# A change to a kernel

A Trainium2 kernel in Tile. Each change is traced through the code before it is run; then its result is given, and at the end why.

## The inputs

From the reference program:

~~~python
D_MODEL = 1024
BATCH = 1
SEQ = 2048
DEPTH = 1
DEC_BATCH = 8
DEC_SEQ = 16
PAST_LEN = 2048
CHUNK = 64
N_META = 16
A_HEADS = 8
A_HEAD_DIM = 64
A_WIDTH = A_HEADS * A_HEAD_DIM
A_DECAY_LORA = 64
A_AAA_LORA = 64
A_GATE_LORA = 128
A_COLS = 3 * A_WIDTH + A_DECAY_LORA + A_AAA_LORA + A_GATE_LORA
B_HEADS = 4
B_HEAD_DIM = 128
B_WIDTH = B_HEADS * B_HEAD_DIM
B_CONV = 4
B_COLS = 4 * B_WIDTH + 2 * B_HEADS
D_MIX = A_WIDTH + B_WIDTH
D_IN = A_COLS + B_COLS
D_FF = 2816
FFN_CONV = 3
RMS_EPS = 1e-6
GN_EPS = 64e-5
kernel_name = "hymba_rwkv7_mlstm_convffn_stream_step"
_first_inputs = setup_inputs
_narrow_inputs = setup_inputs
~~~

The reference program's inputs, by name, type and shape:

~~~text
x_prompt: float32 [1, 2048, 1024]
x_sample: float32 [8, 16, 1024]
state_rwkv_shift: float32 [1, 8, 1792]
state_rwkv_wkv: float32 [1, 8, 8, 64, 64]
state_mlstm_conv: float32 [1, 8, 3, 1024]
state_mlstm_C: float32 [1, 8, 4, 128, 128]
state_mlstm_n: float32 [1, 8, 4, 128]
state_mlstm_m: float32 [1, 8, 4]
state_ffn_conv: float32 [1, 8, 2, 2816]
meta_tokens: float32 [16, 1024]
norm_mix: float32 [1, 1024]
w_in: float32 [1, 1024, 3848]
a_mu: float32 [1, 1792]
a_w0: float32 [1, 512]
a_w2: float32 [1, 64, 512]
a_a0: float32 [1, 512]
a_a2: float32 [1, 64, 512]
a_g2: float32 [1, 128, 512]
a_k_k: float32 [1, 512]
a_k_a: float32 [1, 512]
a_r_k: float32 [1, 512]
a_ln_w: float32 [1, 512]
a_ln_b: float32 [1, 512]
b_conv_w: float32 [1, 4, 1024]
b_conv_b: float32 [1, 1024]
b_i_bias: float32 [1, 4]
b_f_bias: float32 [1, 4]
b_hn_w: float32 [1, 512]
w_out: float32 [1, 1024, 1024]
norm_ffn: float32 [1, 1024]
w_up: float32 [1, 1024, 5632]
ffn_conv_w: float32 [1, 3, 2816]
ffn_conv_b: float32 [1, 2816]
w_down: float32 [1, 2816, 1024]
norm_final: float32 [1024]
~~~

## The kernel

This version passes the check below. Parts that the changes do not touch are left out, as marked.

~~~python
import math
from contextlib import ExitStack
import numpy as np
import concourse.bass as bass
import concourse.tile as tile
from concourse import mybir
from concourse._compat import with_exitstack
F32 = mybir.dt.float32
F32R = mybir.dt.float32r
AF = mybir.ActivationFunctionType
ALU = mybir.AluOpType
PSUM = bass.MemoryType.PSUM
DRAM = bass.MemoryType.DRAM
D = 1024
KD = D // 128
NS, LS = 8, 16
NSAMP = NS * LS
NMETA = 16
SEQ = 2048
NT = NSAMP + NMETA + SEQ
PAD = 48
N0 = 272
NW = 384
SEGS = [(0, N0)] + [(N0 + i * NW, NW) for i in range(5)]
GROUPS = [[0, 1], [2, 3], [4, 5]]
FF = 2816
NFF = FF // 128
CHUNKS = [(0, 5), (5, 10), (10, 14), (14, 18), (18, 22)]
EPS = 1e-6
GN_EPS = 64e-5
NEG = -1.0e30
DK = 128 ** -0.5
CDEC = -0.5 * math.exp(-0.5)
def staggered(segs):
    if len(segs) == 1:
        return [(d, segs[0]) for d in range(KD)]
    a, b = segs
    out = []
    for d in range(KD + 2):
        if d < KD:
            out.append((d, a))
        if d >= 2:
            out.append((d - 2, b))
    return out
PAR = {}
# ... lines 46 to 50 left out
NPAR = _o
# ... lines 52 to 58 left out
    st, inc = (s[:, None] < t[None]), (s[:, None] <= t[None])
# ... lines 60 to 83 left out
CONST, COFF = consts()
@with_exitstack
def trunk_kernel(ctx: ExitStack, tc: tile.TileContext, A):
    nc = tc.nc
    V, S, G, T = nc.vector, nc.scalar, nc.gpsimd, nc.tensor
    cp = ctx.enter_context(tc.tile_pool(name="cp", bufs=1))
    dr = ctx.enter_context(tc.tile_pool(name="dr", bufs=1, space=DRAM))
    wp = ctx.enter_context(tc.tile_pool(name="wp", bufs=1))
    big = ctx.enter_context(tc.tile_pool(name="big", bufs=4))
    cst = cp.tile([128, CONST.shape[1]], F32, name="cst")
    nc.sync.dma_start(cst, A["cst"])
    par = cp.tile([128, NPAR], F32, name="par")
    nc.scalar.dma_start(par, A["par"])
    def C(n, rows=128):
        o, w = COFF[n]
        return cst[:rows, o:o + w]
    def PR(n, i, w=1):
        o = PAR[n][0]
        return par[:, o + i:o + i + w]
    mhalf = cp.tile([128, 8], F32, name="mhalf")
    V.memset(mhalf, -0.5)
    ident, id64, blk, one = C("ident"), C("id64"), C("blk"), C("one")
    def derived(n, w, op):
        t = cp.tile([128, w], F32, name="d_" + n)
        op(t)
        return t
    def half(n):
        w = PAR[n][1]
        return derived(n, w, lambda t: V.tensor_scalar(t, PR(n, 0, w), 0.5, None, op0=ALU.mult))
# ... lines 113 to 115 left out
    yd = [dr.tile([128, KD, n], F32, name=f"yd{s}") for s, (_, n) in enumerate(SEGS)]
    def f32(ap):
        return ap.bitcast(F32)
    def mmd(out, lhsT, rhs, start=True, stop=True):
        for h in (0, 64):
            T.matmul(out[h:h + 64], lhsT[h:h + 64], rhs[h:h + 64], start=start, stop=stop)
    def gemm(ps, pairs):
        n = len(pairs)
        for i, (wh, wl, xh, xl) in enumerate(pairs):
            T.matmul(ps, wh, xh, start=(i == 0), stop=False)
            T.matmul(ps, wh, xl, start=False, stop=False)
            T.matmul(ps, wl, xh, start=False, stop=(i == n - 1))
    def tok_tiles(n):
        return [(o, min(128, n - o)) for o in range(0, n, 128)]
    def rs_bcast(ps, ss, rs, n):
        G.tensor_scalar(rs, ss, 1.0 / D, EPS, op0=ALU.mult, op1=ALU.add)
        G.tensor_tensor(rs, rs, mhalf[:, :3], op=ALU.pow)
        for i, (o, r) in enumerate(tok_tiles(n)):
            T.matmul(ps[:, o:o + r], rs[:r, i:i + 1].to_broadcast([r, 128]), ident[:r, :r], start=True, stop=True)
    def split_acts(name, n, src=None, scale=None):
        hi, lo = (big.tile([128, KD, NW], F32R, name=name + x, tag="big") for x in ("hi", "lo"))
        for k0 in range(0, KD, 2):
            raw = wp.tile([128, 2, NW], F32, name="xraw", tag="xraw", bufs=2)
            if src is not None:
                nc.sync.dma_start(raw[:, :, :n], src[:, k0:k0 + 2])
            if scale is not None:
                for j in range(2):
                    scale(raw[:, j, :n], k0 + j)
            S.copy(hi[:, k0:k0 + 2, :n], raw[:, :, :n])
            V.tensor_tensor(lo[:, k0:k0 + 2, :n], raw[:, :, :n], f32(hi[:, k0:k0 + 2, :n]), op=ALU.subtract)
        return hi, lo
    def load_w(src):
        nk = src.shape[1]
        raw = wp.tile([128, KD, 128], F32, name="wraw", tag="wraw", bufs=2)
        nc.sync.dma_start(raw[:, :nk], src)
        hi = wp.tile([128, KD, 128], F32R, name="whi", tag="w", bufs=6)
        lo = wp.tile([128, KD, 128], F32R, name="wlo", tag="w", bufs=6)
        S.copy(hi[:, :nk], raw[:, :nk])
        V.tensor_tensor(lo[:, :nk], raw[:, :nk], f32(hi[:, :nk]), op=ALU.subtract)
        return hi, lo
    with ExitStack() as p1:
        pool = lambda n, b, **k: p1.enter_context(tc.tile_pool(name=n, bufs=b, **k))
        kp = pool("kp", 1)
        ep = pool("ep", 1)
        sp = pool("sp", 2)
        stp = pool("stp", 2)
        ps = pool("ps", 1, space=PSUM)
        def pt(tag, shape=(128, 512), bufs=None):
            b = {"gm": 2, "a": 2, "iv": 1, "ch": 2, "y": 1}[tag]
            return ps.tile(list(shape), F32, name="ps_" + tag, tag=tag, bufs=b)
        lw2 = kp.tile([128, 2, 512], F32, name="lw2")
        nc.sync.dma_start(lw2, A["lora"])
        shs = kp.tile([128, 14, 8], F32, name="shs")
        nc.sync.dma_start(shs, A["st_shift"])
        cvs = kp.tile([128, 8, 8, 3], F32, name="cvs")
        nc.sync.dma_start(cvs, A["st_conv"])
        ns0 = kp.tile([128, 4, 8], F32, name="ns0")
        nc.sync.dma_start(ns0, A["st_n"])
        gb = kp.tile([4, 10], F32, name="gb")
        nc.sync.dma_start(gb, A["gb"])
        so_sh = kp.tile([128, 14, 9], F32, name="so_sh")
        so_cv = kp.tile([128, 8, 9, 3], F32, name="so_cv")
        so_m = kp.tile([4, 9], F32, name="so_m")
        h_sh = kp.tile([128, 14], F32, name="h_sh")
        h_cv = kp.tile([128, 8, 3], F32, name="h_cv")
        mp = kp.tile([4, 1], F32, name="mp")
        V.memset(mp, 0.0)
        s0 = [big.tile([128, KD * NW], F32, name=f"s0{i}", tag="big") for i in range(2)]
# ... lines 184 to 190 left out
        zrow = kp.tile([4, 1], F32, name="zrow")
        V.memset(zrow, 0.0)
        stk = kp.tile([128, NW], F32, name="stk")
        V.memset(stk, 0.0)
        Z = []
        CN = []
        for u in range(4):
            z = stp.tile([128, 64], F32, name=f"z{u}")
            V.memset(z, 0.0)
            Z.append(z)
            cn = stp.tile([128, 132], F32, name=f"cn{u}")
            V.memset(cn, 0.0)
            CN.append(cn)
        def build_h(s):
            c0, n = SEGS[s]
            tt = tok_tiles(n)
            ss = sp.tile([128, 3], F32, name="ss")
            rs = sp.tile([128, 3], F32, name="rs")
            if n % 128:
                G.memset(ss, 1.0)
            for i, (o, r) in enumerate(tt):
                xt = wp.tile([128, D], F32, name="xt", tag="wraw", bufs=2)
                nc.sync.dma_start(xt[:r], A["x"][c0 + o:c0 + o + r])
                S.activation(xt[:r], xt[:r], AF.Square, accum_out=ss[:r, i:i + 1])
            rb = pt("a")
            rs_bcast(rb, ss, rs, n)
            return split_acts("h", n, A["xT"][:, :, c0:c0 + n], lambda r, k: V.scalar_tensor_tensor(
                r, r, PR("nm", k), rb[:, :n], op0=ALU.mult, op1=ALU.mult))
        def proj(w, h, s):
            n = SEGS[s][1]
            p = pt("gm")
            gemm(p[:, :n], [(w[0][:, k], w[1][:, k], h[0][:, k, :n], h[1][:, k, :n]) for k in range(KD)])
            return p
        def et(tag, w=NW, bufs=2):
            return ep.tile([128, w], F32, name=tag, tag=tag, bufs=bufs)
        def mcols(s):
            return 320 if s == 0 else NW
        def shifted(w, h, s, ct, out):
            n = SEGS[s][1]
            p = proj(w, h, s)
            pb = et("pb", 388, 2)
            last = s == len(SEGS) - 1
            parts = []
            if s == 0:
                sm = pb[:, :136].rearrange("p (s t) -> p s t", t=17)
                V.memset(pb[:, 136:136 + 49], 0.0)
                S.copy(sm[:, :, 1:17], p[:, :128].rearrange("p (s t) -> p s t", t=16))
                S.copy(pb[:, 185:329], p[:, 128:N0])
                G.tensor_copy(sm[:, :, 0:1], shs[:, ct, :].rearrange("p (s o) -> p s o", o=1))
                G.tensor_copy(so_sh[:, ct, 0:8].rearrange("p (s o) -> p s o", o=1), sm[:, :, 16:17])
# ... lines 241 to 243 left out
            else:
                S.copy(pb[:, 1:1 + n], p[:, :n])
                G.tensor_copy(pb[:, 0:1], h_sh[:, ct:ct + 1])
                dst = so_sh[:, ct, 8:9] if last else h_sh[:, ct:ct + 1]
                G.tensor_copy(dst, pb[:, n:n + 1])
                parts = [(pb[:, 1:1 + n], pb[:, 0:n], out[:, :n])]
            for cur, prev, o in parts:
                G.tensor_tensor(o, prev, cur, op=ALU.subtract)
                V.scalar_tensor_tensor(o, o, PR("mu", ct), cur, op0=ALU.mult, op1=ALU.add)
        def eparts(s):
            return [(0, 8, 16, 0), (128, 3, 64, 136)] if s == 0 else [(0, 6, 64, 0)]
        def gates(w, h, s):
            n, m = SEGS[s][1], mcols(s)
            p = proj(w, h, s)
            li, lf, b, ga, gB = (et(t, NW, 1)[0:4] for t in ("th", "ta", "cs", "bf", "yn"))
            ng = ep.tile([4, NW], F32, name="g_ng", tag="g_ng", bufs=2)
            blks = [(0, 8, 16), (128, 3, 64)] if s == 0 else [(0, 3, 128)]
            if s == 0:
                cols = [((0, 128), (0, 128)), ((128, N0), (176, 320))]
                V.memset(li[:, 128:176], NEG)
            else:
                cols = [((0, n), (0, n))]
            for (a0, a1), (b0, b1) in cols:
                S.activation(li[:, b0:b1], p[0:4, a0:a1], AF.Identity, bias=gb[:, 0:1])
                S.activation(lf[:, b0:b1], p[32:36, a0:a1], AF.Identity, bias=gb[:, 1:2])
                S.activation(ga[:, b0:b1], lf[:, b0:b1], AF.Abs)
                S.activation(ga[:, b0:b1], ga[:, b0:b1], AF.Exp, scale=-1.0)
                S.activation(ga[:, b0:b1], ga[:, b0:b1], AF.Ln, bias=1.0)
                V.scalar_tensor_tensor(lf[:, b0:b1], lf[:, b0:b1], 0.0, ga[:, b0:b1], op0=ALU.min, op1=ALU.subtract)
            if s == 0:
                V.memset(lf[:, 128:176], 0.0)
            chunks = [(o + i * bl, bl) for o, nb, bl in blks for i in range(nb)]
            for o, bl in chunks:
                V.tensor_tensor_scan(b[:, o:o + bl], one[0:4].to_broadcast([4, bl]), lf[:, o:o + bl], 0.0, op0=ALU.mult, op1=ALU.add)
            V.tensor_tensor(stk[0:4, :m], li[:, :m], b[:, :m], op=ALU.subtract)
            g = stk[0:4]
            for o, bl in chunks:
                V.tensor_tensor_scan(ga[:, o:o + bl], zrow.to_broadcast([4, bl]), g[:, o:o + bl], NEG, op0=ALU.add, op1=ALU.max)
            decs = sp.tile([4, 11], F32, name="decs")
            m0t = sp.tile([4, 4], F32, name="m0t")
            di = 0
            for o, nb, bl in blks:
# ... lines 286 to 291 left out
                else:
                    V.tensor_copy(m0t[:, 0:1], mp)
                    V.tensor_tensor_scan(m0t[:, 1:4], end(ga), end(b), mp, op0=ALU.max, op1=ALU.add)
                    m0 = m0t[:, 0:3]
                    V.tensor_copy(mp, m0t[:, 3:4])
                    if s == len(SEGS) - 1:
                        V.tensor_copy(so_m[:, 8:9], m0t[:, 3:4])
                m0b = m0.unsqueeze(2).to_broadcast([4, nb, bl])
                V.tensor_tensor(w3(ga), w3(ga), m0b, op=ALU.max)
                gl = end(ga)
                V.tensor_tensor(decs[:, di:di + nb], m0, gl, op=ALU.subtract)
                V.tensor_tensor(w3(gB), w3(g), gl.unsqueeze(2).to_broadcast([4, nb, bl]), op=ALU.subtract)
                S.activation(w3(stk[32:36]), w3(gB), AF.Exp)
                V.tensor_tensor(w3(gB), m0b, w3(ga), op=ALU.subtract)
                S.activation(w3(stk[64:68]), w3(gB), AF.Exp)
                di += nb
            S.activation(decs[:, :di], decs[:, :di], AF.Exp)
            V.tensor_tensor(gB[:, :m], b[:, :m], ga[:, :m], op=ALU.add)
            S.activation(stk[96:100, :m], gB[:, :m], AF.Exp, scale=-1.0)
            V.tensor_scalar(ng[:, :m], ga[:, :m], -1.0, None, op0=ALU.mult)
            tm = ep.tile([128, 4, 4, 4], F32, name="g_tm", tag="g_tm", bufs=2)
            for i, (o, L, _) in enumerate(mchunks(s)):
                q = pt("a")
                if L == 128:
                    T.transpose(q[:, :128], stk[:, o:o + L], ident)
                else:
                    T.matmul(q[:L, :128], stk[:, o:o + L], ident, start=True, stop=True)
                q4 = q[:L, :128].rearrange("p (k e) -> p k e", e=32)[:, :, 0:4]
                S.copy(tm[:L, i], q4)
                V.tensor_scalar(tm[:L, i, 1], tm[:L, i, 1], DK, None, op0=ALU.mult)
            q = pt("a")
            dec = ep.tile([128, 4, 11], F32, name="g_dec", tag="g_dec", bufs=2)
            for hh in range(4):
                T.matmul(q[:, hh * 16:hh * 16 + di], ident[0:4, hh:hh + 1].to_broadcast([4, 128]), decs[:, :di], start=True, stop=True)
            S.copy(dec[:, :, :di], q[:, :64].rearrange("p (h e) -> p h e", e=16)[:, :, :di])
            return ng, tm, dec
        def mchunks(s):
            return [(0, 128, 1), (128, 64, 0), (192, 64, 0), (256, 64, 0)] if s == 0 else [(i * 128, 128, 0) for i in range(3)]
        def store_y(u, s, y):
            n = SEGS[s][1]
            if s == 0:
                nc.sync.dma_start(yd[s][:, u, 0:128], y[:, 0:128])
                nc.sync.dma_start(yd[s][:, u, 128:N0], y[:, 176:320])
            else:
                nc.sync.dma_start(yd[s][:, u], y[:, :n])
        def rwkv(u, s, ws, h, lo1, lo2):
            m = mcols(s)
            rm, km, vm = et("rm"), et("km"), et("vm")
            for w, ct, o in ((ws[1], CT_K + u, km), (ws[0], CT_R + u, rm), (ws[2], CT_V + u, vm)):
                shifted(w, h, s, ct, o)
            us = slice(u * 128, (u + 1) * 128)
            pw = pt("gm")
            T.matmul(pw[:, :m], lw2[0:64, 0, us], lo1[0:64, :m], start=True, stop=True)
            th = et("th", NW, 1)
# ... lines 346 to 355 left out
            def ev(t, p, a):
                o, nb, bl, eo = p
                return t[:, eo:eo + nb * (bl + 1)].rearrange("p (b t) -> p b t", t=bl + 1)[:, :, a:a + bl]
            def cv(t, p):
                o, nb, bl, eo = p
                return t[:, o:o + nb * bl].rearrange("p (b t) -> p b t", t=bl)
# ... lines 362 to 372 left out
            pls = sp.tile([128, 11], F32, name="pls", tag="pls", bufs=3)
# ... lines 374 to 379 left out
            V.tensor_scalar(kf[:, :m], ta[:, :m], ka2[:, u:u + 1], ka1[:, u:u + 1], op0=ALU.mult, op1=ALU.add)
            sq = et("sq", NW, 1)
            S.activation(sq[:, :m], km[:, :m], AF.Square, scale=PR("k_k", u))
            kb = ep.tile([128, 2, NW], F32, name="kb", tag="kb", bufs=2)
            ar = ep.tile([128, 2, NW], F32, name="ar", tag="ar", bufs=2)
            kE = cs
            G.tensor_tensor(kE[:, :m], km[:, :m], cs[:, :m], op=ALU.mult)
            for p in parts:
                V.scalar_tensor_tensor(cv(ar[:, 0], p), cv(km, p), PR("k_k", u), ev(e1, p, 0), op0=ALU.mult, op1=ALU.mult)
                G.tensor_tensor(cv(ar[:, 1], p), cv(rm, p), ev(e1, p, 1), op=ALU.mult)
            V.tensor_tensor(kb[:, 0, :m], kE[:, :m], bf[:, :m], op=ALU.mult)
            V.tensor_tensor(kb[:, 1, :m], kE[:, :m], kf[:, :m], op=ALU.mult)
            G.tensor_tensor(kf[:, :m], km[:, :m], kf[:, :m], op=ALU.mult)
            V.scalar_tensor_tensor(rm[:, :m], rm[:, :m], PR("r_k", u), kf[:, :m], op0=ALU.mult, op1=ALU.mult)
            nch = m // 64
            cl = lambda c: slice(c * 64, (c + 1) * 64)
            pq = pt("a")
            for c in range(nch):
                mmd(pq[:, c:c + 1], sq[:, cl(c)], one)
            r2 = sp.tile([128, 6], F32, name="r2")
            V.tensor_scalar(r2[:, :nch], pq[:, :nch], 1e-12, None, op0=ALU.add)
            V.reciprocal(r2[:, :nch], r2[:, :nch])
            py = pt("y", (128, 6, 64))
            if s == 0:
                zs, sz = zs2[u % 2], sz2[u % 2]
                nc.sync.dma_start(zs, A["st_wkv"][u])
                psz = pt("a", (128, 2, 128))
                for q in range(8):
                    mmd(psz[:, :, q * 16:(q + 1) * 16], zs[:, q], ar[:, :, q * 16:(q + 1) * 16])
                S.copy(sz, psz)
            cgroups = [[0, 1], [2, 3], [4]] if s == 0 else [[0, 1], [2, 3], [4, 5]]
            ad = dr.tile([6, 128, 16], F32, name=f"ad{u}_{s}")
            cm = sp.tile([128, 6, 16], F32, name="cm", tag="cm", bufs=1)
            SC, TK, SG = {}, {}, {}
            for cg in cgroups:
                smp = s == 0 and cg[0] == 0
                k = len(cg)
                psS = pt("a", (128, 2, 2, 128))
                for i, c in enumerate(cg):
                    for X in range(2):
                        mmd(psS[:, i, X], kb[:, X, cl(c)], ar[:, :, cl(c)])
                mk = C("msk")[:, 128:256] if smp else C("msk")[:, 0:128]
                sc = sp.tile([128, 2, 320], F32, name="scs", tag="scs", bufs=6)
                for i, c in enumerate(cg):
                    V.scalar_tensor_tensor(sc[:, i, 0:128], psS[:, i, 0], r2[:, c:c + 1], mk, op0=ALU.mult, op1=ALU.mult)
                dg = sp.tile([128, 2, 4, 16], F32, name="dg", tag="dg", bufs=1)
# ... lines 426 to 434 left out
                tk = sp.tile([128, 2, 2, 64], F32, name="tk", tag="tk", bufs=6)
# ... lines 436 to 446 left out
            bt = sp.tile([48, 16, 16], F32, name="bt", tag="bt", bufs=1)
            nc.sync.dma_start(ad[:nch].rearrange("c p j -> p c j"), cm[:, :nch])
            nc.sync.dma_start(bt[:nb].rearrange("q i j -> q (i j)"), ad[:nch].rearrange("c (g i) j -> (c g) (i j)", i=16))
            tb = sp.tile([48, 2, 16, 16], F32, name="tb", tag="tb", bufs=1)
            tmp = sp.tile([48, 64], F32, name="ttmp", tag="ttmp", bufs=1)
            G.tensor_copy(tb[:nb, 0], C("id16")[:nb].rearrange("p (i j) -> p i j", j=16))
            for j in range(15):
                x, y = 15 - j, j + 1
                tv = tmp[:nb, :x * y].rearrange("p (x y) -> p x y", y=y)
                G.tensor_tensor(tv, bt[:nb, j, j + 1:].unsqueeze(2).to_broadcast([nb, x, y]),
                                tb[:nb, 0, j, :y].unsqueeze(1).to_broadcast([nb, x, y]), op=ALU.mult)
                G.tensor_tensor(tb[:nb, 0, j + 1:, :y], tb[:nb, 0, j + 1:, :y], tv, op=ALU.subtract)
            G.tensor_copy(tb[:nb, 1], tb[:nb, 0].rearrange("p i j -> p j i"))
            td = dr.tile([2, nb, 256], F32, name=f"td{u}_{s}")
            nc.sync.dma_start(td[:].rearrange("a q e -> q a e"), tb[:nb].rearrange("p a i j -> p a (i j)"))
            ct = sp.tile([128, 2 * nch, 16], F32, name="ct", tag="ct", bufs=1)
            nc.sync.dma_start(ct, td[:].rearrange("a (c g) (i j) -> (g i) (a c) j", g=8, j=16))
            TAg = []
            for cg in cgroups:
                TA = sp.tile([128, 2, 2, 64], F32, name="TA", tag="TA", bufs=6)
                TAg.append(TA)
                k, c0 = len(cg), cg[0]
                for a in range(2):
                    G.tensor_tensor(TA[:, a, :k].rearrange("p c (b j) -> p c b j", j=16),
                                    ct[:, a * nch + c0:a * nch + c0 + k].unsqueeze(2).to_broadcast([128, k, 4, 16]),
                                    C("seq4").unsqueeze(1).unsqueeze(3).to_broadcast([128, k, 4, 16]), op=ALU.mult)
            def chain():
                st = sp.tile([128, 6, 6], F32, name="bst")
                mv = sp.tile([128, 6, 2], F32, name="bmv")
                def levels(cg, TA):
                    k, c0 = len(cg), cg[0]
                    if s > 0 or c0 > 0:
                        cL = sp.tile([128, 2, 2, 64], F32, name="cL", tag="cL", bufs=2)
                        lev = C("lev").rearrange("p (l t) -> p l t", t=64)
                        for i, c in enumerate(cg):
                            V.tensor_tensor(cL[:, :, i], SC[c][:, 0:64].unsqueeze(1).to_broadcast([128, 2, 64]), lev, op=ALU.mult)
                        for l in range(2):
                            pi = pt("iv", (128, 2, 2, 64))
                            for i, c in enumerate(cg):
                                mmd(pi[:, 0, i], cL[:, l, i], TA[:, 0, i])
                            wv = sp.tile([128, 2, 64], F32, name="wv", tag="wv")
                            S.copy(wv[:, :k], pi[:, 0, :k])
                            pj = pt("iv", (128, 2, 2, 64))
                            for i, c in enumerate(cg):
                                mmd(pj[:, 0, i], TA[:, 1, i], wv[:, i])
                                if l == 0:
                                    mmd(pj[:, 1, i], wv[:, i], TA[:, 1, i])
                            V.tensor_tensor(TA[:, :2 - l, :k], TA[:, :2 - l, :k], pj[:, :2 - l, :k], op=ALU.subtract)
                    pp = pt("iv", (128, 2, 128))
                    for i, c in enumerate(cg):
                        mmd(pp[:, i], TA[:, 0, i], SC[c][:, 64:192])
                    S.activation(SG[c0][:, :k, 64:192], pp[:, :k], AF.Copy, scale=-1.0)
                for gi, cg in enumerate(cgroups):
                    levels(cg, TAg[gi])
                    smp = s == 0 and cg[0] == 0
                    for i, c in enumerate(cg):
# ... lines 503 to 507 left out
                        else:
                            mmd(pw[:, :64], ar[:, 0, cl(c)], Z[u], start=False, stop=True)
                        wt = sp.tile([128, 64], F32, name="wt", tag="wt")
                        S.copy(wt, pw[:, :64])
                        pz = pt("ch")
                        if smp:
                            e4 = C("seq4").unsqueeze(2).to_broadcast([128, 4, 64])
                            V.tensor_tensor(uv[:, 0], vt.unsqueeze(1).to_broadcast([128, 4, 64]), e4, op=ALU.mult)
                            V.tensor_tensor(uv[:, 1], wt.unsqueeze(1).to_broadcast([128, 4, 64]), e4, op=ALU.mult)
                            mmd(pz[:, :256], kt, uv[:, 0].rearrange("p q d -> p (q d)"), start=True, stop=False)
                            mmd(pz[:, :256], sc[:, 128:192], uv[:, 1].rearrange("p q d -> p (q d)"), start=False, stop=True)
                        else:
                            cc = c - 2 if s == 0 else c
                            pl = pls[:, 11 - pn + cc:12 - pn + cc]
                            mmd(pz[:, :64], kt, vt, start=True, stop=False)
                            mmd(pz[:, :64], sc[:, 128:192], wt, start=False, stop=True)
                            zf = sp.tile([128, 64], F32, name="zf", tag="zf")
                            S.activation(zf, Z[u], AF.Copy, scale=pl)
                            zn = stp.tile([128, 64], F32, name=f"z{u}")
                            V.scalar_tensor_tensor(zn, pz[:, :64], pl, zf, op0=ALU.mult, op1=ALU.add)
                        mmd(py[:, c], sc[:, 256:320], vt, start=True, stop=False)
                        if smp:
                            mmd(py[:, c], sz[:, 1, cl(c)], id64, start=False, stop=False)
                        else:
                            mmd(py[:, c], ar[:, 1, cl(c)], Z[u], start=False, stop=False)
                        mmd(py[:, c], sc[:, 64:128], wt, start=False, stop=True)
                        V.bn_stats(st[:, c], py[:, c])
                        V.bn_aggr(mv[:, c], st[:, c])
                        if smp:
                            zn = zs[:, c * 4:c * 4 + 4]
                            V.tensor_tensor(zn, pz[:, :256].rearrange("p (q d) -> p q d", d=64), zn, op=ALU.add)
                            pl = pls[:, c * 4:c * 4 + 4].unsqueeze(2)
                            V.tensor_tensor(zn, zn, pl.to_broadcast([128, 4, 64]), op=ALU.mult)
                            nc.scalar.dma_start(A["o_swkv"][u, :, c * 4:c * 4 + 4], zn)
                        else:
                            Z[u] = zn
                return lambda: post(st, mv)
            def post(st, mv):
                rs = sp.tile([128, 6], F32, name="brs")
                G.tensor_scalar(rs[:, :nch], mv[:, :nch, 1], GN_EPS, None, op0=ALU.add)
                G.tensor_tensor(rs[:, :nch], rs[:, :nch], mhalf[:, :nch], op=ALU.pow)
                yn = et("yn", NW, 1)
                for c in range(nch):
                    V.tensor_scalar(yn[:, cl(c)], py[:, c], mv[:, c, 0:1], rs[:, c:c + 1], op0=ALU.subtract, op1=ALU.mult)
                pyt = pt("iv")
                for c in range(nch):
                    mmd(pyt[:, cl(c)], yn[:, cl(c)], id64)
                y = et("yo", NW, 2)
                S.activation(y[:, :m], pyt[:, :m], AF.Identity, bias=PR("ln_b", u), scale=PR("ln_w", u))
                G.tensor_tensor(y[:, :m], y[:, :m], bo[:, :m], op=ALU.add)
                G.tensor_tensor(y[:, :m], y[:, :m], gg[:, :m], op=ALU.mult)
                store_y(u, s, y)
            return chain
        def conv4(w, h, s, j, out):
            n = SEGS[s][1]
            p = proj(w, h, s)
            pb = et("pb", 388, 2)
            if s == 0:
                sm = pb[:, :152].rearrange("p (s t) -> p s t", t=19)
                V.memset(pb[:, 152:203], 0.0)
                S.copy(sm[:, :, 3:19], p[:, :128].rearrange("p (s t) -> p s t", t=16))
                S.copy(pb[:, 203:347], p[:, 128:N0])
                G.tensor_copy(sm[:, :, 0:3], cvs[:, j])
                G.tensor_copy(so_cv[:, j, 0:8], sm[:, :, 16:19])
# ... lines 572 to 590 left out
        def mlstm(hd, s, ws, h, gt):
            ng, tm, dec = gt
            n, m = SEGS[s][1], mcols(s)
            qs, ks, vs = et("rm"), et("km"), et("vm")
            conv4(ws[0], h, s, hd, qs)
            conv4(ws[1], h, s, 4 + hd, ks)
            cols = [((0, 128), (0, 128)), ((128, N0), (176, 320))] if s == 0 else [((0, n), (0, n))]
            p = proj(ws[2], h, s)
            og = et("og", NW, 1)
            if s == 0:
                G.memset(vs[:, 128:176], 0.0)
                G.memset(og[:, 128:176], 0.0)
            for (a0, a1), (b0, b1) in cols:
                S.copy(vs[:, b0:b1], p[:, a0:a1])
            p = proj(ws[3], h, s)
            for (a0, a1), (b0, b1) in cols:
                S.activation(og[:, b0:b1], p[:, a0:a1], AF.Tanh, scale=0.5)
            V.tensor_scalar(og[:, :m], og[:, :m], hnh[:, hd:hd + 1], hnh[:, hd:hd + 1], op0=ALU.mult, op1=ALU.add)
            chs = mchunks(s)
            nd = ep.tile([128, 4, 132], F32, name="nd", tag="nd", bufs=1)
            ss = sp.tile([128, 4], F32, name="mss")
            for i, (o, L, smp) in enumerate(chs):
                cc = slice(o, o + L)
                psT = pt("a", (128, 2, 128))
                for j, src in enumerate((vs, ks)):
                    if L == 128:
                        T.transpose(psT[:, j], src[:, cc], ident)
                    else:
                        T.matmul(psT[:L, j], src[:, cc], ident, start=True, stop=True)
                vt = sp.tile([128, 132], F32, name="vt", tag="vt")
                G.memset(vt[:, 128:129], 1.0)
                S.copy(vt[:L, :128], psT[:L, 0])
                kw = sp.tile([128, 128], F32, name="kw", tag="kw")
                S.activation(kw[:L], psT[:L, 1], AF.Copy, scale=tm[:L, i, 1, hd:hd + 1])
                psS = pt("a", (128, 2, 128))
                T.matmul(psS[:L, 0, :L], ks[:, cc], qs[:, cc], start=True, stop=True)
                T.matmul(psS[:L, 1, :L], ident[0:4, hd:hd + 1].to_broadcast([4, L]), ng[:, cc], start=True, stop=True)
                wv = sp.tile([128, 128], F32, name="mw", tag="mw")
                mk = C("mm")[:L, 128:128 + L] if smp else C("mm")[:L, 0:L]
                V.scalar_tensor_tensor(wv[:L, :L], psS[:L, 1, :L], tm[:L, i, 0, hd:hd + 1], mk, op0=ALU.add, op1=ALU.min)
                S.activation(wv[:L, :L], wv[:L, :L], AF.Exp)
                V.scalar_tensor_tensor(wv[:L, :L], psS[:L, 0, :L], DK, wv[:L, :L], op0=ALU.mult, op1=ALU.mult)
                if smp:
                    cns = cns2[hd % 2]
                    nc.sync.dma_start(cns[:, :, :128], A["st_C"][hd])
                    G.tensor_copy(cns[:, :, 128:129], ns0[:, hd].unsqueeze(2))
                    V.tensor_tensor(qn.rearrange("p (q t) -> p q t", t=16), qs[:, cc].rearrange("p (q t) -> p q t", t=16),
                                    ns0[:, hd].unsqueeze(2).to_broadcast([128, 8, 16]), op=ALU.mult)
                    psq = pt("a")
                    for q in range(8):
                        T.matmul(psq[:, q * 16:(q + 1) * 16], cns[:, q, :128], qs[:, q * 16:(q + 1) * 16], start=True, stop=True)
                    S.copy(cq, psq[:, :128])
                pn = pt("a", (128, 2, 256))
                T.matmul(pn[:L, 0, :129], wv[:L, :L], vt[:L, :129], start=True, stop=True)
                if smp:
                    T.transpose(pn[:, 1, :128], cq, ident)
                    T.matmul(pn[:, 1, 128:129], qn, one, start=True, stop=True)
                else:
                    T.matmul(pn[:L, 1, :129], qs[:, cc], CN[hd][:, :129], start=True, stop=True)
                ti = sp.tile([128, 132], F32, name="ti", tag="ti")
                S.activation(ti[:L, :129], pn[:L, 1, :129], AF.Copy, scale=tm[:L, i, 2, hd:hd + 1])
                V.tensor_tensor(nd[:L, i, :129], pn[:L, 0, :129], ti[:L, :129], op=ALU.add)
                S.activation(ti[:L, :128], nd[:L, i, :128], AF.Square, accum_out=ss[:L, i:i + 1])
                if smp:
                    for q0, q1 in ((0, 3), (3, 6), (6, 8)):
                        k, w = q1 - q0, (q1 - q0) * 129
                        V.tensor_tensor(ve[:, :k], vt[:, :129].unsqueeze(1).to_broadcast([128, k, 129]),
                                        C("seq8")[:, q0:q1].unsqueeze(2).to_broadcast([128, k, 129]), op=ALU.mult)
                        pc = pt("a")
                        T.matmul(pc[:, :w], kw, ve[:, :k].rearrange("p q d -> p (q d)"), start=True, stop=True)
                        for q in range(q0, q1):
                            V.scalar_tensor_tensor(cns[:, q, :129], cns[:, q, :129], dec[:, hd, q:q + 1],
                                                   pc[:, (q - q0) * 129:(q - q0 + 1) * 129], op0=ALU.mult, op1=ALU.add)
                    nc.scalar.dma_start(A["o_sC"][hd], cns[:, :, :129])
                else:
                    di = i + 7 if s == 0 else i
                    pc = pt("a")
                    T.matmul(pc[:, :129], kw[:L], vt[:L, :129], start=True, stop=True)
                    cn = stp.tile([128, 132], F32, name=f"cn{hd}")
                    V.scalar_tensor_tensor(cn[:, :129], CN[hd][:, :129], dec[:, hd, di:di + 1], pc[:, :129], op0=ALU.mult, op1=ALU.add)
                    CN[hd] = cn
            fb = sp.tile([128, 4, 3], F32, name="mfb")
            batches = [(0, 1, 128), (1, 4, 64)] if s == 0 else [(0, 3, 128)]
# ... lines 674 to 677 left out
                V.reciprocal(f0, f0)
                V.tensor_tensor(f1, f0, f0, op=ALU.mult)
                V.tensor_tensor(f1, f1, ss[:L, a:b], op=ALU.mult)
                G.tensor_scalar(f1, f1, 1.0 / 128, EPS, op0=ALU.mult, op1=ALU.add)
                G.tensor_tensor(f1, f1, mhalf[:L, :b - a], op=ALU.pow)
                V.tensor_tensor(f2, f0, f1, op=ALU.mult)
            pyt = pt("a")
            for i, (o, L, smp) in enumerate(chs):
                V.tensor_scalar(nd[:L, i, :128], nd[:L, i, :128], fb[:L, i, 2:3], None, op0=ALU.mult)
                if L == 128:
                    T.transpose(pyt[:, o:o + L], nd[:, i, :128], ident)
                else:
                    T.matmul(pyt[:, o:o + L], nd[:L, i, :128], ident[:L, :L], start=True, stop=True)
            y = et("yo", NW, 2)
            V.tensor_tensor(y[:, :m], pyt[:, :m], og[:, :m], op=ALU.mult)
            store_y(4 + hd, s, y)
        slots = [(s, u, u) for s in range(len(SEGS)) for u in range(4)]
        slots = slots[:-2] + [(5, 2, None), (5, 3, 2), (5, None, 3)]
        pend = None
        h = build_h(0)
        for s, u, hd in slots:
            post = pend() if pend else None
            pend = None
            if u == 0:
                m = mcols(s)
                lo1 = et("lo1", NW, 1)
                shifted(load_w(A["w_in"][CT_WA]), h, s, CT_WA, lo1)
                S.activation(lo1[0:64, :m], lo1[0:64, :m], AF.Tanh)
                lo2 = et("lo2", NW, 1)
                shifted(load_w(A["w_in"][CT_G]), h, s, CT_G, lo2)
                S.activation(lo2[:, :m], lo2[:, :m], AF.Tanh, scale=0.5)
# ... lines 709 to 711 left out
            if u == 0:
                gt = gates(load_w(A["w_in"][CT_GATE]), h, s)
            if hd is not None:
                mlstm(hd, s, [load_w(A["w_in"][c + hd]) for c in (CT_Q2, CT_K2, CT_V2, CT_O2)], h, gt)
            if post:
                post()
            if u == 1 and s + 1 < len(SEGS):
                hn_ = build_h(s + 1)
            if u == 3 and s + 1 < len(SEGS):
                h = hn_
        for u in range(4):
            nc.scalar.dma_start(A["o_pwkv"][u], Z[u])
            nc.scalar.dma_start(A["o_pC"][u], CN[u][:, :129])
# ... lines 725 to 727 left out
    with ExitStack() as p2:
        pool = lambda n, b, **k: p2.enter_context(tc.tile_pool(name=n, bufs=b, **k))
# ... lines 730 to 732 left out
        ep = pool("ep2", 2)
        sp = pool("sp2", 2)
        ps = pool("ps2", 1, space=PSUM)
        def pt(tag, shape=(128, 512)):
            b = {"up": 4, "dn": 3, "rb": 1}[tag]
            return ps.tile(list(shape), F32, name="pf_" + tag, tag=tag, bufs=b)
        fst = kp.tile([128, NFF, 8, 2], F32, name="fst")
        nc.scalar.dma_start(fst, A["st_ffn"])
        h_f = kp.tile([128, NFF, 2], F32, name="h_f")
        so_ffn = kp.tile([128, NFF, 9, 2], F32, name="so_ffn")
        def square_sum(acc, src, k, n):
            if k == 0:
                S.activation(acc[:, :n], src, AF.Square)
                return
            q = ep.tile([128, NW], F32, name="nsq", tag="nsq")
            S.activation(q[:, :n], src, AF.Square)
            (V if k == KD - 1 else G).tensor_tensor(acc[:, :n], acc[:, :n], q[:, :n], op=ALU.add)
        def rstd(acc, n):
            pr = pt("rb")
            tt = tok_tiles(n)
            ss = sp.tile([128, 3], F32, name="ss")
            rs = sp.tile([128, 3], F32, name="rs")
# ... lines 755 to 763 left out
        def mm(tag, w, x, n):
            p = pt(tag)
            gemm(p[:, :n], [(w[0][:, i], w[1][:, i], xh, xl) for i, (xh, xl) in enumerate(x)])
            return p[:, :n]
        def kparts(h, n):
            return [(h[0][:, k, :n], h[1][:, k, :n]) for k in range(KD)]
        CM = max(b - a for a, b in CHUNKS)
        for segs in GROUPS:
            X, H, Q = {}, {}, {}
            for s in segs:
                c0, n = SEGS[s]
                X[s] = accp.tile([128, KD, NW], F32, name="x2", tag="x2")
                nc.scalar.dma_start(X[s][:, :, :n], A["xT"][:, :, c0:c0 + n])
                H[s] = split_acts("y", n, yd[s])
                Q[s] = ep.tile([128, NW], F32, name="nacc", tag="nacc")
            W = {}
# ... lines 780 to 786 left out
            for s in segs:
# ... lines 788 to 791 left out
                Q[s] = ep.tile([128, NW], F32, name="nacc", tag="nacc")
            for f0, f1 in CHUNKS:
                gl = {}
                for f in range(f0, f1):
                    wu, wg = load_w(A["w_up"][f]), load_w(A["w_up"][NFF + f])
                    for s in segs:
# ... lines 798 to 800 left out
                        ub = ep.tile([128, 388], F32, name="ub", tag="ub")
                        ac = ep.tile([128, NW], F32, name="ac", tag="ac")
# ... lines 803 to 822 left out
                        th = ep.tile([128, NW], F32, name="fth", tag="fth")
# ... lines 824 to 826 left out
                        gh = gp.tile([128, NW], F32R, name="gh", tag="g", bufs=4 * CM + 6)
                        gw = gp.tile([128, NW], F32R, name="gw", tag="g", bufs=4 * CM + 6)
# ... lines 829 to 831 left out
                W = {}
# ... lines 833 to 848 left out
_OUTS = {"o_y": (128, KD, NT), "o_shift": (128, 14, 9), "o_conv": (128, 8, 9, 3), "o_m": (4, 9),
# ... lines 850 to 857 left out
    def vec(v):
        return v.reshape(-1, 128).T
# ... lines 860 to 868 left out
    def tiles(w):
        return w.reshape(w.shape[0] // 128, 128, w.shape[1] // 128, 128).transpose(2, 1, 0, 3)
# ... lines 871 to 893 left out
    sz = o["o_swkv"].reshape(8, 64, 8, 64).transpose(2, 0, 3, 1)
# ... lines 895 to 904 left out
def kernel(**inputs):
# ... lines 906 to 910 left out
    for name, a in layout(inputs).items():
        arrays[f"in_{name}_dram"] = a
        aps[name] = nc.dram_tensor(f"in_{name}_dram", a.shape, F32, kind="ExternalInput").ap()
    for name, shape in _OUTS.items():
        aps[name] = nc.dram_tensor(f"out_{name}_dram", shape, F32, kind="ExternalOutput").ap()
# ... lines 916 to 920 left out
~~~

## The check

Each version is built for the chip and then run in the instruction-level simulator with its race detector on. The run must end, and the outputs must be finite and agree with the reference within bounds. A version can fail by a data race, a semaphore race, a deadlock, NaN or inf, wrong values, a read of memory that it has not written, or a refusal by the build. The simulator fills memory that was never written with NaN and refuses most reads of bytes that still belong to an earlier tile. Tile gives a tile its slot at its first write; tiles of one tag take their slots in the order in which the code first writes them, while other ready work may be reordered; a deadlock over slots is found when the kernel is built.

## Change 1, to the kernel above

~~~diff
--- before.py
+++ after.py
@@ -161,7 +161,7 @@
         stp = pool("stp", 2)
         ps = pool("ps", 1, space=PSUM)
         def pt(tag, shape=(128, 512), bufs=None):
-            b = {"gm": 2, "a": 2, "iv": 1, "ch": 2, "y": 1}[tag]
+            b = {"gm": 2, "a": 1, "m": 1, "iv": 1, "ch": 2, "y": 1}[tag]
             return ps.tile(list(shape), F32, name="ps_" + tag, tag=tag, bufs=b)
         lw2 = kp.tile([128, 2, 512], F32, name="lw2")
         nc.sync.dma_start(lw2, A["lora"])
@@ -212,7 +212,7 @@
                 xt = wp.tile([128, D], F32, name="xt", tag="wraw", bufs=2)
                 nc.sync.dma_start(xt[:r], A["x"][c0 + o:c0 + o + r])
                 S.activation(xt[:r], xt[:r], AF.Square, accum_out=ss[:r, i:i + 1])
-            rb = pt("a")
+            rb = pt("m")
             rs_bcast(rb, ss, rs, n)
             return split_acts("h", n, A["xT"][:, :, c0:c0 + n], lambda r, k: V.scalar_tensor_tensor(
                 r, r, PR("nm", k), rb[:, :n], op0=ALU.mult, op1=ALU.mult))
@@ -311,7 +311,7 @@
             V.tensor_scalar(ng[:, :m], ga[:, :m], -1.0, None, op0=ALU.mult)
             tm = ep.tile([128, 4, 4, 4], F32, name="g_tm", tag="g_tm", bufs=2)
             for i, (o, L, _) in enumerate(mchunks(s)):
-                q = pt("a")
+                q = pt("m")
                 if L == 128:
                     T.transpose(q[:, :128], stk[:, o:o + L], ident)
                 else:
@@ -319,7 +319,7 @@
                 q4 = q[:L, :128].rearrange("p (k e) -> p k e", e=32)[:, :, 0:4]
                 S.copy(tm[:L, i], q4)
                 V.tensor_scalar(tm[:L, i, 1], tm[:L, i, 1], DK, None, op0=ALU.mult)
-            q = pt("a")
+            q = pt("m")
             dec = ep.tile([128, 4, 11], F32, name="g_dec", tag="g_dec", bufs=2)
             for hh in range(4):
                 T.matmul(q[:, hh * 16:hh * 16 + di], ident[0:4, hh:hh + 1].to_broadcast([4, 128]), decs[:, :di], start=True, stop=True)
@@ -611,7 +611,7 @@
             ss = sp.tile([128, 4], F32, name="mss")
             for i, (o, L, smp) in enumerate(chs):
                 cc = slice(o, o + L)
-                psT = pt("a", (128, 2, 128))
+                psT = pt("m", (128, 2, 128))
                 for j, src in enumerate((vs, ks)):
                     if L == 128:
                         T.transpose(psT[:, j], src[:, cc], ident)
@@ -622,7 +622,7 @@
                 S.copy(vt[:L, :128], psT[:L, 0])
                 kw = sp.tile([128, 128], F32, name="kw", tag="kw")
                 S.activation(kw[:L], psT[:L, 1], AF.Copy, scale=tm[:L, i, 1, hd:hd + 1])
-                psS = pt("a", (128, 2, 128))
+                psS = pt("m", (128, 2, 128))
                 T.matmul(psS[:L, 0, :L], ks[:, cc], qs[:, cc], start=True, stop=True)
                 T.matmul(psS[:L, 1, :L], ident[0:4, hd:hd + 1].to_broadcast([4, L]), ng[:, cc], start=True, stop=True)
                 wv = sp.tile([128, 128], F32, name="mw", tag="mw")
@@ -636,11 +636,11 @@
                     G.tensor_copy(cns[:, :, 128:129], ns0[:, hd].unsqueeze(2))
                     V.tensor_tensor(qn.rearrange("p (q t) -> p q t", t=16), qs[:, cc].rearrange("p (q t) -> p q t", t=16),
                                     ns0[:, hd].unsqueeze(2).to_broadcast([128, 8, 16]), op=ALU.mult)
-                    psq = pt("a")
+                    psq = pt("m")
                     for q in range(8):
                         T.matmul(psq[:, q * 16:(q + 1) * 16], cns[:, q, :128], qs[:, q * 16:(q + 1) * 16], start=True, stop=True)
                     S.copy(cq, psq[:, :128])
-                pn = pt("a", (128, 2, 256))
+                pn = pt("m", (128, 2, 256))
                 T.matmul(pn[:L, 0, :129], wv[:L, :L], vt[:L, :129], start=True, stop=True)
                 if smp:
                     T.transpose(pn[:, 1, :128], cq, ident)
@@ -656,7 +656,7 @@
                         k, w = q1 - q0, (q1 - q0) * 129
                         V.tensor_tensor(ve[:, :k], vt[:, :129].unsqueeze(1).to_broadcast([128, k, 129]),
                                         C("seq8")[:, q0:q1].unsqueeze(2).to_broadcast([128, k, 129]), op=ALU.mult)
-                        pc = pt("a")
+                        pc = pt("m")
                         T.matmul(pc[:, :w], kw, ve[:, :k].rearrange("p q d -> p (q d)"), start=True, stop=True)
                         for q in range(q0, q1):
                             V.scalar_tensor_tensor(cns[:, q, :129], cns[:, q, :129], dec[:, hd, q:q + 1],
@@ -664,7 +664,7 @@
                     nc.scalar.dma_start(A["o_sC"][hd], cns[:, :, :129])
                 else:
                     di = i + 7 if s == 0 else i
-                    pc = pt("a")
+                    pc = pt("m")
                     T.matmul(pc[:, :129], kw[:L], vt[:L, :129], start=True, stop=True)
                     cn = stp.tile([128, 132], F32, name=f"cn{hd}")
                     V.scalar_tensor_tensor(cn[:, :129], CN[hd][:, :129], dec[:, hd, di:di + 1], pc[:, :129], op0=ALU.mult, op1=ALU.add)
@@ -681,7 +681,7 @@
                 G.tensor_scalar(f1, f1, 1.0 / 128, EPS, op0=ALU.mult, op1=ALU.add)
                 G.tensor_tensor(f1, f1, mhalf[:L, :b - a], op=ALU.pow)
                 V.tensor_tensor(f2, f0, f1, op=ALU.mult)
-            pyt = pt("a")
+            pyt = pt("m")
             for i, (o, L, smp) in enumerate(chs):
                 V.tensor_scalar(nd[:L, i, :128], nd[:L, i, :128], fb[:L, i, 2:3], None, op0=ALU.mult)
                 if L == 128:
~~~

### Trace

**Step 1. Hunks in order.**
1. `pt` in the first phase: tag "a" drops from 2 slots to 1, and a new tag "m" gets 1.
2. `build_h`: `rb`, [128,512] F32, moves from "a" to "m".
3. `gates`, transposes of `stk`: `q` moves to "m".
4. `gates`, decay broadcast: the second `q` moves to "m".
5. `mlstm`: `psT`, [128,2,128], moves to "m".
6. `mlstm`: `psS` moves to "m".
7. `mlstm`, sample chunk: `psq` moves to "m".
8. `mlstm`: `pn`, [128,2,256], moves to "m".
9. `mlstm`, sample branch: `pc` moves to "m".
10. `mlstm`, other branch: `pc` moves to "m".
11. `mlstm`: the last `pyt` moves to "m".

No shape, index or engine changes. What stays on "a" in print: `pq`, `psz` and `psS` of `rwkv`.

**Step 2. Bank count.** Each tile is at most 512 fp32, which is one 2 KiB bank. After the change: gm 2 + a 1 + m 1 + iv 1 + ch 2 + y 1 = 8. The Trainium skill's PSUM page gives 8 banks per partition. The space fits, and the same eight banks were used before (2+2+1+2+1). The second phase has its own `pt` and pool.

**Step 3. Can "m" run on one slot inside `gates`?** For s = 0 `mchunks` gives four trips. Each `q` is written by a transpose or matmul, then read by `S.copy(tm[:L, i], q4)`. The following `V.tensor_scalar` reads `tm`, not `q`. So `q` is free before the next trip's write. The decay `q` has four matmuls and one `S.copy(dec...)`. No "m" tile is needed while another is still owed a read, so `gates` closes.

**Step 4. The same question inside `mlstm`, s = 0.** Trip i = 0 (L = 128, smp = 1): `psT` is read into `vt` and `kw`, both before the first write of `psS`. `psS` is read by two `V.scalar_tensor_tensor` instructions into `wv`; neither needs `psq` or `pn`. `psq` is copied into `cq`. `pn` needs `wv`, `vt`, `cq` and `qn`, all in SBUF, and is read into `ti` and `nd`. Three `pc` tiles follow, each consumed by its own loop over q. Trips 1 to 3 run `psT`, `psS`, `pn`, `pc` likewise. `pyt` takes its inputs from `nd`, which is SBUF. Within the function the chain is strictly serial and can finish on one slot.

**Step 5. Does "a" with one slot hold up in `rwkv`?** `pq` is read by `V.tensor_scalar(r2...)` before `psz` is written; `psz` is copied by `S.copy(sz, psz)` before `psS`. The printed reads of `psS` go to `sc`. Lines 346 to 355, 426 to 434 and 436 to 446 are left out, so the remaining uses are not visible. The printed ones close.

**Step 6. How long does `rb` hold its slot?** `rs_bcast` first writes it, and the `scale` lambda reads `rb[:, :n]` for every k. In `split_acts` the loop `for k0 in range(0, KD, 2)` makes four trips, so the last read of `rb` is in trip k0 = 6. Each trip takes an "xraw" tile, `bufs=2`. A raw tile is free only after `S.copy(hi[...], raw)` and `V.tensor_tensor(lo[...], raw, ...)`. Trips 0 and 2 can scale into the two raw slots. Trip 4 needs the first raw tile released, which needs `hi` and `lo` to have slots in "big". So the question becomes: when does "big" give slots to `hi` and `lo`?

**Step 7. Slots of "big".** The pool has `bufs=4`. Tag "big" is taken by the two `s0` tiles and by `hi` and `lo` of `build_h(0)`. That is four. `build_h(1)` is called at s = 0, u = 1 (`if u == 1 and s + 1 < len(SEGS)`), and its `hi` and `lo` are the fifth and sixth. The pair from `build_h(0)` is still read at (0,2) and (0,3), since `h = hn_` comes only after u = 3. So two slots can come in time only from both `s0` tiles.

**Step 8. When are the `s0` tiles last used?** Lines 184 to 190, directly after their creation, are left out. `zs2`, `sz2`, `cns2`, `qn`, `cq` and `ve` have no printed definition, and `s0` has no printed use; all six are used only in segment 0. That points to these workspaces being views into `s0`, though the definitions are not visible. On that reading, `cns2[hd % 2]` is used in `mlstm` for hd = 2 and 3 at s = 0, and `zs2`/`sz2` for u = 2 and 3. At least one `s0` tile stays owed to `mlstm` work of (0,2) and (0,3).

**Step 9. The order before the change.** `rb` of `build_h(1)` held one "a" slot through (0,2) and (0,3), and all other "a" tiles ran through the second. By steps 3 to 5 the printed ones can. This also answers step 5's doubt for segment 0: one remaining slot already carried `rwkv` there.

**Step 10. The order after the change.** `rb` of `build_h(1)` takes the only "m" slot at (0,1). The next "m" tile in code order is `psT` of `mlstm(2, 0, ...)` at (0,2). Its first write waits for `rb` to be released. That waits for trips 4 and 6 of `split_acts`, then for a raw slot, then for writes to `hi` and `lo` of segment 1, then for both `s0` tiles. Those wait for the sample-chunk work of `mlstm` hd = 2, for example the `psq` matmuls from `cns` and the `o_sC` store, which come after `psT`. The chain returns to its start. Reordering does not help: tiles of one tag are first written in code order, so `psT` cannot pass `rb`.

**Step 11. Later segments, for comparison.** For s ≥ 1 `build_h(s + 1)` takes slots whose last reads precede it in code. There `rb` drains freely. Only the handover from segment 0 to 1 closes the loop.

**Step 12. Weighing.** Banks, shapes and operands are sound, and values would not change. The one fault is the slot cycle "m" → "xraw" → "big" → `mlstm` → "m" at (0,2). It does not depend on timing and should be met when the kernel is built. The remaining doubt is the unseen carving of `s0`. The forecast is a deadlock.

Verdict before the run: it deadlocks (chance of passing: 8 in 100).

### Result

The version deadlocked.

~~~text
DeadlockException: Deadlock detected!
Tile xraw_2044 (needed by I-2045, InstDMACopy from kernel.py::140) is waiting for a slot of tag 'xraw' (without tag= or offset=, a tile's tag is its name) of pool 'wp' (bufs=2); all of that tag's slots are held by xraw_2032, xraw_2038.
Tile vt_2865 (needed by I-2866, InstMemset from kernel.py::621) is waiting for a slot of tag 'vt' (without tag= or offset=, a tile's tag is its name) of pool 'sp' (bufs=2); all of that tag's slots are held by vt_2785, vt_2839.
Tile og_3661 (needed by I-3663, InstMemset from kernel.py::602) is waiting for a slot of tag 'og' (without tag= or offset=, a tile's tag is its name) of pool 'ep' (bufs=1); all of that tag's slots are held by og_2747.
Tile hhi_2030 (needed by I-2036, InstTensorCopy from kernel.py::144) is waiting for a slot of tag 'big' of pool 'big' (bufs=4); all of that tag's slots are held by hhi_170, hlo_171, s00_130, s01_131.
Tile ps_m_2782 (needed by I-2783, InstMatmult from kernel.py::617) is waiting for a slot of tag 'm' of pool 'ps' (bufs=1); all of that tag's slots are held by ps_m_2024.
Tile ps_ch_3067 (needed by I-3068, InstMatmult from kernel.py::121) is waiting for a slot of tag 'ch' of pool 'ps' (bufs=2); all of that tag's slots are held by ps_ch_2985, ps_ch_3010.
Tile ps_iv_2972 (needed by I-2973, InstMatmult from kernel.py::121) is waiting for a slot of tag 'iv' of pool 'ps' (bufs=1); all of that tag's slots are held by ps_iv_2953.
Tile vm_3547 (needed by I-3662, InstMemset from kernel.py::601) is waiting for a slot of tag 'vm' (without tag= or offset=, a tile's tag is its name) of pool 'ep' (bufs=2); all of that tag's slots are held by vm_2633, vm_3185.
Tile gg_3304 (needed by I-3305, InstTensorCopy from kernel.py::354) is waiting for a slot of tag 'gg' (without tag= or offset=, a tile's tag is its name) of pool 'ep' (bufs=2); all of that tag's slots are held by gg_1433, gg_2390.
[cut]
~~~

## Trying a fix

Step 10 found it: `psT` (ps_m_2782, line 617) waits for `rb` (ps_m_2024), xraw_2044 behind xraw_2032 and xraw_2038, and hhi_2030 behind s00_130, s01_131, hhi_170 and hlo_171. Segment 1's `build_h` must follow segment 0's last "m" and `h` uses; no bank is spare.

~~~diff
--- before.py
+++ after.py
@@ -716,5 +716,5 @@
             if post:
                 post()
-            if u == 1 and s + 1 < len(SEGS):
+            if u == (3 if s == 0 else 1) and s + 1 < len(SEGS):
                 hn_ = build_h(s + 1)
             if u == 3 and s + 1 < len(SEGS):
~~~

After `mlstm` at (0,3), every read of segment 0's `hi` and `lo` precedes `build_h(1)`, so two "big" slots free without "m", and `rb` drains before the next `gates`. `chain` of (0,3) prints only "iv" and "ch", and `py` of "y". No space is added. The risk is a left-out use of "a" in `rwkv` that needs two slots; step 9 speaks against it, as one slot already carried (0,2) and (0,3). Chance of passing: 90 in 100.

The patched version passed the check.

The patched version passed, so the cycle is cured for the check with both tags at one slot; it was not run on a chip. It gives up the early placing of `build_h(1)` beside (0,2) and (0,3). "must follow" is too strong: copying `rb` to SBUF right after `rs_bcast` would also free "m", space permitting, untested. That `rwkv` runs on one "a" slot rested on left-out lines; the pass bears it out.

## Why change 1 failed

The rule that decides it is in the check's text: tiles of one tag are first written in code order, so `psT` cannot pass `rb`, and `rb` cannot drain until the next activation pair has "big" slots. The message shows all four "big" slots held. The printed lines put the last reads of the segment-0 pair at (0,3), after `psT` in the code; that the `s0` tiles also wait for work behind `psT` is step 8's inference. Before the change "a" had two slots: `rb` could hold one while `mlstm` ran through the other.

On a chip. The build stops while the instructions are being ordered, so no program exists and nothing reaches a chip.

The trace in hindsight. The forecast was right, by the right cause. One count is false: step 1 lists eleven hunks, but `psq` and `pn` (its items 7 and 8) share one hunk, so the diff has ten, with eleven changed lines; nothing rests on it. Step 10 decided it.

Step 8 rested on left-out lines: that `cns2`, `zs2` and the rest are views into `s0` was inferred. The message settles that both `s0` tiles and both segment-0 activation tiles were still held, but does not print the views. Step 9's account of the old "a" slots is an inference too, consistent with the pass of the first kernel. The patched version bears out step 5, since `rwkv` ran with one "a" slot. It also agrees with step 11: `build_h(s + 1)` for s ≥ 1 stayed at u = 1, and the build found no cycle there.

To carry over. When a change leaves a long-lived tile and short-lived ones fewer slots of a shared tag, follow what the long-lived tile's last read waits for through every other tag, and check whether any of that waits for a later tile of the same tag that can get no slot until the long-lived tile is released.
